# A change to a kernel

A Trainium2 kernel in Tile. Each change is traced through the code before it is run; then its result is given, and at the end why.

## The inputs

From the reference program:

~~~python
D_MODEL = 1024
BATCH = 1
SEQ = 256
DEPTH = 2
GRID_W = 64
CTX_LEN = 256
RWKV_WIDTH = D_MODEL // 2
RWKV_HEAD = 64
RWKV_HEADS = RWKV_WIDTH // RWKV_HEAD
DECAY_LORA = 64
ICLR_LORA = 64
GATE_LORA = 128
CONV_WIDTH = D_MODEL - RWKV_WIDTH
CONV_K = 3
LNX_EPS = 64e-5
DIFF_HEADS = 4
DIFF_HEAD = 64
DIFF_VHEAD = 2 * DIFF_HEAD
DIFF_WIDTH = DIFF_HEADS * DIFF_VHEAD
NA_HEADS = 8
NA_HEAD = 64
NA_WIDTH = NA_HEADS * NA_HEAD
NA_MAX_ROWS = 8
NA_COLS = 16
ROPE_BASE = 10000.0
Q_BLOCK = 128
SUBLN_EPS = 1e-5
N_GROUPS = 4
EXPERTS_PER_GROUP = 4
N_EXPERTS = N_GROUPS * EXPERTS_PER_GROUP
TOP_K_IN_GROUP = 2
D_EXPERT = 512
RMS_EPS = 1e-6
N_EVEN = (DEPTH + 1) // 2
N_ODD = DEPTH // 2
EVEN_WIDTHS = (RWKV_WIDTH, RWKV_WIDTH, RWKV_WIDTH, DECAY_LORA, DECAY_LORA, ICLR_LORA, ICLR_LORA, GATE_LORA, CONV_WIDTH, CONV_WIDTH, CONV_WIDTH)
EVEN_PROJ = sum(EVEN_WIDTHS)
ODD_PROJ = sum(ODD_WIDTHS)
kernel_name = 'hybrid_rwkv7_shortconv_diffattn_natten_hmoe'
F32 = jnp.float32
~~~

The reference program's inputs, by name, type and shape:

~~~text
x: float32 [1, 256, 1024]
c: float32 [1, 1024]
ctx: float32 [1, 256, 1024]
c_ctx: float32 [1024]
ada_w: float32 [2, 1024, 6144]
ada_b: float32 [2, 6144]
norm_g: float32 [2, 2, 1024]
final_g: float32 [1024]
ev_w_in: float32 [1, 1024, 3456]
ev_w_out: float32 [1, 1024, 1024]
ev_decay_w0: float32 [1, 2, 512]
ev_decay_up: float32 [1, 2, 64, 512]
ev_iclr_a0: float32 [1, 2, 512]
ev_iclr_up: float32 [1, 2, 64, 512]
ev_gate_up: float32 [1, 128, 512]
ev_k_k: float32 [1, 512]
ev_k_a: float32 [1, 512]
ev_r_k: float32 [1, 8, 64]
ev_lnx_w: float32 [1, 512]
ev_lnx_b: float32 [1, 512]
ev_conv_w: float32 [1, 3, 512]
od_w_in: float32 [1, 1024, 3072]
od_w_out: float32 [1, 1024, 1024]
od_lambda: float32 [1, 4, 64]
od_subln: float32 [1, 128]
od_rel_bias: float32 [1, 8, 15, 31]
moe_wg: float32 [2, 1024, 4]
moe_bg: float32 [2, 4]
moe_we: float32 [2, 1024, 16]
moe_be: float32 [2, 16]
moe_w1: float32 [2, 16, 1024, 512]
moe_w3: float32 [2, 16, 1024, 512]
moe_w2: float32 [2, 16, 512, 1024]
~~~

## The kernel

This version passes the check below. Parts that the changes do not touch are left out, as marked.

~~~python
import itertools
import math
from contextlib import ExitStack, contextmanager
import numpy as np
import concourse.bass as bass
import concourse.tile as tile
from concourse import mybir
from concourse._compat import with_exitstack
F32 = mybir.dt.float32
F32R = mybir.dt.float32r
BF16 = mybir.dt.bfloat16
I32 = mybir.dt.int32
# ... lines 13 to 15 left out
PSUM = bass.MemoryType.PSUM
DRAM = bass.MemoryType.DRAM
P = 128
D = 1024
# ... lines 20 to 31 left out
def host_consts():
# ... lines 33 to 39 left out
    c[:, C_TRI:C_TRI + 128] = p[:, None] < j[None]
    c[:, C_ONE:C_ONE + 128] = 1.0
    c[:, C_IOTA:C_IOTA + 128] = j[None]
    m = np.arange(64)
    c[:, C_PI:C_PI + 128] = 8 * (p[:, None] % 2) + j[None] // 16 == j[None] % 16
    c[:, C_BM:C_BM + 64] = (p[:, None] % 64) // 16 == m[None] // 16
    c[:, C_SMALL:C_SMALL + 4] = [4, 3, 2, 1]
    c[:, C_SMALL + 4:C_SMALL + 20] = np.arange(16)
# ... lines 48 to 55 stand in the diff
    p = np.arange(P)
    inv = np.float32(10000.0) ** (-np.arange(16, dtype=np.float32) / np.float32(16))
    t = np.arange(L)
    pos = np.stack([t // 64, t % 64]).astype(np.float32)
    ang = pos[(p % 64) // 32] * inv[p % 16][:, None]
    c[:, 0:256] = np.cos(ang)
    c[:, 256:512] = np.where(((p % 32) < 16)[:, None], -np.sin(ang), np.sin(ang))
    c[p, 512 + (p ^ 16)] = 1.0
# ... lines 64 to 77 left out
def host_arrays(x):
    names = ["x", "ctx", "ada_w", "ada_b", "norm_g", "final_g", "ev_w_in", "ev_w_out", "ev_decay_up", "ev_iclr_up",
             "ev_gate_up", "od_w_in", "od_w_out", "od_lambda", "od_subln", "moe_w1", "moe_w3", "moe_w2"]
# ... lines 81 to 90 left out
def tile_kernel(ctx: ExitStack, tc: tile.TileContext, I, out, stage=99, dbg=None):
    nc = tc.nc
    dbg = dbg or {}
    mm, act = nc.tensor.matmul, nc.scalar.activation
    V, G = nc.vector, nc.gpsimd
# ... lines 96 to 98 left out
    cp = ctx.enter_context(tc.tile_pool(name="cp", bufs=1))
    ring0 = ctx.enter_context(tc.tile_pool(name="ring", bufs=NRING))
    slots = [(ring0, "w", NRING, None)] * NRING
    turn = [0]
    halves = {}
    def unit(shape):
# ... lines 105 to 108 left out
        if half == 0:
            halves[tag] = pool.tile([P, 2, D], F32, tag=tag, name="w", bufs=n)
# ... lines 111 to 114 left out
    def psum(**banks):
        es_ps.close()
        psums.clear()
        pp = es_ps.enter_context(tc.tile_pool(name="pp", bufs=1, space=PSUM))
        psums.update({t: (pp, n) for t, n in banks.items()})
    dr = ctx.enter_context(tc.tile_pool(name="dr", bufs=1, space=DRAM))
# ... lines 121 to 127 left out
    def ps(nm, tag="ps"):
        pp, n = psums.get(tag) or psums["ps"]
        return pp.tile([P, 512], F32, tag=tag if tag in psums else "ps", name=nm, bufs=n)
# ... lines 131 to 144 left out
    def split(src, hi, lo):
        for inst in (act(hi, src, AF.Copy), V.tensor_tensor(lo, src, hi.bitcast(F32), op=ALU.subtract)):
            if token[0]:
                inorder(inst, token[0])
# ... lines 149 to 162 left out
    def ada_steps(l, g):
# ... lines 164 to 170 left out
        for k in range(8):
            for h in range(2):
                w = unit([1024])
                c0 = g * 2048 + h * 1024
                nc.sync.dma_start(w, I["ada_w"][l, k * 128:(k + 1) * 128, c0:c0 + 1024])
# ... lines 176 to 178 left out
                if (k, h) != (7, 1):
                    yield
        sb = abt
        V.tensor_tensor(sb, acc, abt, op=ALU.add)
# ... lines 183 to 188 left out
        else:
            for i in range(2):
                nc.gpsimd.dma_start(bass.AP(tensor=adaD.tensor, offset=adaD.offset + (l * 2 + i) * 6144 + g * 2048,
                                            ap=[[512, 4], [1, 512]]), sb[i:128:32])
        yield
    def ada_group(l, g):
        for _ in ada_steps(l, g):
            pass
    def bcast(pool, tag, l, i, v, bufs=1, n=D, off=0, dst=None):
        t = pool.tile([P, n], F32, tag=tag, name=tag, bufs=bufs) if dst is None else dst
        nc.gpsimd.dma_start(t, bass.AP(tensor=adaD.tensor, offset=adaD.offset + (l * 2 + i) * 6144 + v * D + off,
                                       ap=[[0, P], [1, n]]))
        return t
    def token_tile(xs, t):
        return xs[t // 2][:, t % 2, :]
    def norm_T(l, xs, npool, hhi, hlo, tags):
        xn = [cp.tile([P, 2, D], F32, tag=tg, name="xn") for tg in ("x3", "x4")]
        st = npool.tile([P, 4], F32, tag="st", name="st")
        for t in range(4):
            act(token_tile(xn, t), token_tile(xs, t), AF.Square, accum_out=st[:, t:t + 1])
        V.tensor_scalar(st, st, 1.0 / D, 1e-6, op0=ALU.mult, op1=ALU.add)
        act(st, st, AF.Sqrt)
        V.reciprocal(st, st)
        for t in range(4):
            V.tensor_scalar(token_tile(xn, t), token_tile(xs, t), st[:, t:t + 1], None, op0=ALU.mult)
        mcol = npool.tile([P, 2, 8], F32, tag="mcol", name="mcol")
        sc = adaC[:, 2:4, :, :].rearrange("p j m i -> p i (j m)")
        sh = adaC[:, 0:2, :, :].rearrange("p j m i -> p i (j m)")
        gcol = cols[:, PC["ng"] + l * 16:PC["ng"] + l * 16 + 8]
        for i in range(2):
            V.scalar_tensor_tensor(mcol[:, i, :], sc[:, i, :], 1.0, gcol, op0=ALU.add, op1=ALU.mult)
        for k in range(8):
            tp = ps("nT")
            for t in range(4):
                nc.tensor.transpose(tp[:, t * 128:(t + 1) * 128], token_tile(xn, t)[:, k * 128:(k + 1) * 128], ident)
            hf = npool.tile([P, 512], F32, tag=tags[k % 2], name="hf")
            for i in range(2):
                s = slice(256, 512) if i == 0 else slice(0, 256)
# ... lines 227 to 240 stand in the diff
            G.tensor_tensor(sc[i], sc[i], ngb, op=ALU.mult)
            G.tensor_tensor(sc[i], sc[i], ngb, op=ALU.add)
        for t in (2, 3, 0, 1):
            i, c = 1 if t < 2 else 0, slice(t * 128, t * 128 + 128)
            n, s = token_tile(xn, t), st[:, t, 0:1]
# ... lines 246 to 252 stand in the diff
            V.reciprocal(s, s)
            for g in range(2):
                hs = slice(g * 512, g * 512 + 512)
                V.scalar_tensor_tensor(n[:, hs], n[:, hs], s, sh[i][:, hs], op0=ALU.mult, op1=ALU.add)
                tp = ps("nT")
# ... lines 258 to 280 stand in the diff
            order = [(k, a) for k in range(8) for a in range(len(tiles))]
            for k, a in order if h == 0 else sorted(order, key=lambda o: (o[1], o[0])):
                c = slice(a * 128, a * 128 + 128)
                whi, wlo = ws[k]
                mm(accs[a], ohi[:, k, c], whi, start=(k == 0), stop=False)
                mm(accs[a], ohi[:, k, c], wlo, start=False, stop=False)
                mm(accs[a], olo[:, k, c], whi, start=False, stop=(k == 7))
                if k == 7:
                    t = tiles[a]
                    tt = pool.tile([P, 512], F32, tag="wt", name="wt", bufs=2)
                    V.tensor_tensor(tt, accs[a], g1[1 if t < 2 else 0], op=ALU.mult)
                    (G if h == 0 and a % 2 else V).tensor_tensor(token_tile(x1, t)[:, hs], tt, token_tile(x1, t)[:, hs],
                                                                 op=ALU.add)
                    done(a, h)
# ... lines 295 to 297 left out
    def moe(l, tiles, cap, ng, x1, pm, pn, hhi, hlo):
        NT, Z = len(tiles), 14 * cap
        nconds = 2 if l == 0 else 1
        yD = dr.tile([Z + P, D], F32, name="yD") if l == 0 else None
        hD = dr.tile([NT * P, D], F32, name=f"hD{l}")
# ... lines 303 to 311 left out
        nc.gpsimd.dma_start(rt, I["rt"][l])
        wge = rt[:, 0:160].rearrange("p (k n) -> p k n", k=8)
        lg = pm.tile([P, NT, 20], F32, name="lg")
        st = pm.tile([P, NT, 2], F32, name="st2")
        ngb = pn.tile([P, D], F32, tag="hT", name="ngb")
        nc.gpsimd.dma_start(ngb, bass.AP(tensor=I["norm_g"].tensor,
                                         offset=I["norm_g"].offset + (2 * l + 1) * D, ap=[[0, P], [1, D]]))
        sc2 = [bcast(pn, f"sc2{i}", l, i, 4) for i in range(nconds)]
        sh2 = [bcast(pn, f"sh2{i}", l, i, 3) for i in range(nconds)]
        for i in range(nconds):
            V.scalar_tensor_tensor(sc2[i], sc2[i], 1.0, ngb, op0=ALU.add, op1=ALU.mult)
        hold = {}
        def token_norm(a, h):
            t = tiles[a]
            i = 1 if t < 2 else 0
            hs_ = slice(h * 512, h * 512 + 512)
            if h == 0 and a % 2 == 0:
                hold[a // 2] = cp.tile([P, 2, D], F32, tag=("x4", "x3")[a // 2], name="hfs")
            hf, s = hold[a // 2][:, a % 2, :], st[:, a, 0:1]
            act(hf[:, hs_], token_tile(x1, t)[:, hs_], AF.Square, accum_out=st[:, a, h:h + 1])
            V.tensor_tensor(hf[:, hs_], token_tile(x1, t)[:, hs_], sc2[i][:, hs_], op=ALU.mult)
            if h == 0:
                return
            V.tensor_tensor(s, s, st[:, a, 1:2], op=ALU.add)
            V.tensor_scalar(s, s, 1.0 / D, 1e-6, op0=ALU.mult, op1=ALU.add)
# ... lines 337 to 340 left out
            for g in range(2):
                hs_ = slice(g * 512, g * 512 + 512)
# ... lines 343 to 346 left out
            acc2 = ps("rl", "rl")
            hT2 = pn.tile([P, D], F32, tag="hT", name="hT")
            for g in range(2):
                acc = ps("rT", "rT")
# ... lines 351 to 360 left out
        def route():
# ... lines 362 to 411 left out
            def rest():
                g_, s_ = T_([NT, 4], "g_"), T_([NT], "s_")
# ... lines 414 to 426 left out
                for j, f in enumerate((f1, f2)):
                    t16 = T_([NT, 16], f"t16{j}")
                    if l == 0:
# ... lines 430 to 434 left out
                        V.tensor_scalar(ra, ra, float(cap), None, op0=ALU.is_lt)
# ... lines 436 to 446 left out
                V.tensor_scalar(over, rk0, float(cap), None, op0=ALU.is_ge)
                V.tensor_tensor(over, over, comb, op=ALU.mult)
                V.tensor_scalar(cm, cm, float(cap), 16.0, op0=ALU.is_gt, op1=ALU.mult)
                V.tensor_copy(nexp, cm)
            return rest
        def experts(pe, ysb, rest, spare=None):
            N = ng * cap
            NG = 16 // ng
            groups = {}
            def lists(g):
                Pg = pe.tile([P, NT, N] if l == 0 else [P, NT, ng, 2, cap], F32R, tag="Pg", name="Pg")
                iota = cst[:, C_IOTA:C_IOTA + cap]
                for a in range(NT):
                    if l == 1:
                        V.tensor_tensor(Pg[:, a], iota[:, None, None, :].to_broadcast([P, ng, 2, cap]),
                                        rk[:, a, g * ng:(g + 1) * ng, None, None].to_broadcast([P, ng, 2, cap]),
                                        op=ALU.is_equal)
                    elif g == 0 or a % 2:
                        V.tensor_tensor(Pg[:, a].rearrange("p (e c) -> p e c", e=ng),
                                        iota[:, None, :].to_broadcast([P, ng, cap]),
                                        rk[:, a, g * ng:(g + 1) * ng, None].to_broadcast([P, ng, cap]), op=ALU.is_equal)
                    else:
                        for e in range(ng):
                            G.tensor_scalar(Pg[:, a, e * cap:(e + 1) * cap], iota, rk[:, a, g * ng + e:g * ng + e + 1],
                                            None, op0=ALU.is_equal)
                XT = [pe.tile([P, 8, N], dt, tag=f"XT{i}", name="XT", bufs=2)
                      for i, dt in enumerate((F32R, F32R) if l == 0 else (F32,))]
                groups[g] = (Pg, XT)
            def gather(g, k):
# ... lines 476 to 481 left out
                if l == 0:
                    split(acc[:, 0:N], XT[0][:, k], XT[1][:, k])
                else:
                    act(XT[0][:, k], acc[:, 0:N], AF.Copy)
            def start0(e, es_, XT):
                hs = []
                for m in ("moe_w1", "moe_w3"):
                    acc = ps("h", "h")
# ... lines 490 to 497 stand in the diff
                            mm(acc[0:cap, :], XT[0][:, k, es_], whi[:, kk_], start=(k == 0), stop=False)
                            mm(acc[0:cap, :], XT[0][:, k, es_], wlo[:, kk_], start=False, stop=False)
                            mm(acc[0:cap, :], XT[1][:, k, es_], whi[:, kk_], start=False, stop=(k == 7))
                        if hh < 3 or m == "moe_w1":
                            yield
                gg = pe.tile([P, 512], F32, tag="gg", name="gg", bufs=l + 1)
                act(gg[0:cap], hs[0], AF.Silu)
                V.tensor_tensor(gg[0:cap], gg[0:cap], hs[1], op=ALU.mult)
                yield gg
            def finish0(e, gg):
                acc = ps("gT", "gT")
                for f in range(4):
                    nc.tensor.transpose(acc[:, f * cap:(f + 1) * cap], gg[0:cap, f * 128:(f + 1) * 128],
                                        ident[0:cap, 0:cap])
                gT = [pe.tile([P, 4, cap], F32R, tag=f"gT{i}", name="gT", bufs=2) for i in range(2)]
                split(acc[:, 0:4 * cap].rearrange("p (f c) -> p f c", f=4), *gT)
                y = [ps("y0", "y"), ps("y1", "y")]
# ... lines 515 to 528 stand in the diff
                for hh in range(4):
                    ws = [wload(I[m][l, e, hh * 256:(hh + 1) * 256, :], 2, 512) for m in ("moe_w1", "moe_w3")]
                    for kk_ in range(2):
                        k = hh * 2 + kk_
                        for j in range(2):
                            mm(acc[64 * j:64 * j + 64, :], XT[0][:, k, es_], ws[j][:, kk_, :],
                               start=(k == 0), stop=(k == 7))
                    if hh < 3:
                        yield
# ... lines 538 to 540 left out
                yield gg
            def finish1(e, gg):
                acc = ps("gT", "gT")
                for f in range(4):
                    nc.tensor.transpose(acc[:, f * cap:(f + 1) * cap], gg[64:128, f * 128:(f + 1) * 128],
                                        ident[64:128, 64:128])
                gT = pe.tile([P, 4, cap], F32, tag="gT", name="gT", bufs=2)
                act(gT, acc[:, 0:4 * cap].rearrange("p (f c) -> p f c", f=4), AF.Copy)
                y = ps("y0", "y")
                for f in range(4):
                    w = unit([1024])
                    nc.sync.dma_start(w, I["moe_w2"][l, e, f * 128:(f + 1) * 128, :])
                    for h in range(2):
                        mm(y[64 * h:64 * h + 64, :], gT[:, f, :], w[:, h * 512:(h + 1) * 512],
# ... lines 555 to 557 left out
            def beyond(room):
# ... lines 559 to 564 left out
                with tc.For_i(0, n, 1) as e:
                    V.tensor_copy(oc[:, :, None], over[:, :, bass.ds(e, 1)])
                    for a, t in enumerate(tiles):
                        nc.sync.dma_start(hb, hD[a * P:(a + 1) * P, :])
                        for k in range(8):
                            acc = ps("fT", "gT")
# ... lines 571 to 573 left out
                        for f in range(4):
                            for j, m in enumerate(("moe_w1", "moe_w3")):
                                nc.sync.dma_start(wb, I[m][l, bass.ds(e, 1), :, f * 128:(f + 1) * 128]
# ... lines 577 to 584 left out
                            acc = ps("fT", "gT")
                            nc.tensor.transpose(acc[:, 0:128], gb, ident)
                            V.tensor_copy(gTb, acc[:, 0:128])
                            nc.sync.dma_start(w2b, I["moe_w2"][l, bass.ds(e, 1), f * 128:(f + 1) * 128, :]
# ... lines 589 to 591 left out
                        for h in range(2):
                            hs_ = slice(h * 512, (h + 1) * 512)
                            V.scalar_tensor_tensor(hb[:, hs_], y[h], oc[:, a:a + 1], g2[t][:, hs_],
                                                   op0=ALU.mult, op1=ALU.mult)
                            V.tensor_tensor(token_tile(x1, t)[:, hs_], hb[:, hs_], token_tile(x1, t)[:, hs_], op=ALU.add)
            def begin(e):
                g, j = divmod(e, ng)
                return start(e, slice(j * cap, (j + 1) * cap), groups[g][1])
# ... lines 600 to 607 left out
            def add_y(t, hs_, y, tt, eng=V):
                V.tensor_tensor(tt, y, g2[t][:, hs_], op=ALU.mult)
                eng.tensor_tensor(token_tile(x1, t)[:, hs_], tt, token_tile(x1, t)[:, hs_], op=ALU.add)
            def all0():
                zt = ysb[:, 1, :]
                G.memset(zt, 0.0)
                nc.gpsimd.dma_start(yD[Z:Z + P, :], zt)
                rooms = []
                order = [(2, 2), (3, 3), (0, 0), (1, 1)]
                r = slice(0, cap)
                steps = begin(0)
                for e in range(16):
                    g, j = divmod(e, ng)
                    if j == 0 and g + 1 < NG:
                        lists(g + 1)
                    if e == 15:
# ... lines 624 to 630 stand in the diff
                                G.tensor_tensor(token_tile(x1, t), y0, token_tile(x1, t), op=ALU.add)
                    else:
                        for gg in steps:
                            pass
                        token[0] = "last" if e == 14 else None
                        steps = begin(e + 1)
                        next(steps)
                        token[0] = None
                    if e == 13:
# ... lines 640 to 642 left out
                        for i in range(2):
                            acc = ps("PT", "gT")
                            for a in range(NT):
                                one = groups[NG - 1][0][:, a, N - (2 - i) * cap:N - (1 - i) * cap].bitcast(F32)
# ... lines 647 to 653 left out
                    if e < 14:
# ... lines 655 to 657 left out
                        nc.gpsimd.dma_start(yD[e * cap:(e + 1) * cap, :], o[r, :])
                    else:
                        for h in range(2):
                            weighted(y[h], sw[r, e - 14:e - 13], yhi(e - 14, h)[r], ylo(e - 14, h)[r])
                    gather_next(e)
                    if e == 12:
                        for t in [cp.tile([P, 2, D], F32, tag="x3", name="room")] + [
                                pe.tile([P, N * 8 // D, D], F32, tag=f"XT{i}", name="room", bufs=2) for i in range(2)]:
# ... lines 666 to 675 stand in the diff
                    for h in range(2):
                        acc = ps("sc", "h")
                        for i in range(2):
                            mm(acc, PT[r, i, a], yhi(i, h)[r], start=(i == 0), stop=False)
                            mm(acc, PT[r, i, a], ylo(i, h)[r], start=False, stop=(i == 1))
                        hs_ = slice(h * 512, h * 512 + 512)
                        add_y(t, hs_, acc, ysb[:, a % 2, hs_])
            def all1():
                accs = [[ps("ac", "acc") for _ in range(2)] for _ in range(2)]
                def places(g):
                    PT = pe.tile([P, ng, NT, 128], F32R, tag="PT", name="PT", bufs=2)
                    sw = pe.tile([P, ng], F32, tag="sw", name="sw", bufs=2)
                    for j in range(ng):
                        acc = ps("PT", "gT")
                        ones_ = [groups[g][0][:, a, j].rearrange("p i c -> p (i c)").bitcast(F32) for a in range(NT)]
                        for a, one in enumerate(ones_):
                            nc.tensor.transpose(acc[:, a * 128:(a + 1) * 128], one, ident)
                        for a, one in enumerate(ones_):
# ... lines 694 to 699 left out
                for e in range(16):
# ... lines 701 to 707 left out
                    if e < 15:
                        steps = begin(e + 1)
                        next(steps)
# ... lines 711 to 713 left out
                    for a in range(2):
                        for h in range(2):
                            r = slice(64 * h, 64 * h + 64)
# ... lines 717 to 721 left out
                    if e == 12:
                        rooms = []
                        for t in (cp.tile([P, 2, D], F32, tag="x3", name="room"),
                                  pe.tile([P, 2, D], F32, tag="XT0", name="room", bufs=2)):
                            rooms += [t[:, i, :] for i in range(2)]
                        beyond(rooms)
                warm(AF.Sqrt, yhi)
                for a, t in enumerate(tiles):
                    for h in range(2):
                        add_y(t, slice(h * 512, h * 512 + 512), accs[a][h],
# ... lines 732 to 736 left out
            g2t = cp.tile([P, 2, D], F32, tag="x4", name="g2t")
# ... lines 738 to 742 left out
    psum(ps=3, pj=2, lv=2, ad=1)
    ada_group(0, 0)
    es_rw = ctx.enter_context(ExitStack())
    pP = es_rw.enter_context(tc.tile_pool(name="pP", bufs=1))
    rT, kT, vT, kkn = (pP.tile([P, 4, 512], F32, tag=t, name=t) for t in ("rT", "kT", "vT", "kkn"))
# ... lines 748 to 779 left out
    def features(step):
# ... lines 781 to 786 left out
        AR = AR4[step % 4]
# ... lines 788 to 791 left out
        G.tensor_tensor(sw, Lp, sw, op=ALU.subtract)
# ... lines 793 to 808 left out
        for hp in range(2):
# ... lines 810 to 813 left out
    def gram(step):
        AR, BK = st_[step]["AR"], st_[step]["BK"]
        AT = (cp.tile([P, 2, 8, 128], F32, tag="x3", name="AT") if step % 3 == 2 else
              cp.tile([P, 2, 8, 128], F32, tag="x", name="AT", bufs=2))
# ... lines 818 to 831 left out
        for hp in range(2):
# ... lines 833 to 838 left out
    def inverse(step):
        AT = st_[step]["AT"]
        NK, Q = NK2[step % 2], Q3[step % 3]
        xs = dr.tile([8, P, 16], F32, tag="xs", name="xs", bufs=2)
        for hp in range(2):
# ... lines 844 to 847 left out
        for hp in range(2):
# ... lines 849 to 852 left out
        nc.sync.dma_start(X, bass.AP(tensor=xs.tensor, offset=xs.offset, ap=[[256, 64], [0, 2], [1, 256]]))
# ... lines 854 to 868 left out
        nc.sync.dma_start(bass.AP(tensor=xt.tensor, offset=xt.offset + 16384, ap=[[128, 128], [1, 128]]), TT)
# ... lines 870 to 884 left out
        for n, hp, rs in both:
# ... lines 886 to 889 left out
        for n, hp, rs in both:
# ... lines 891 to 894 left out
        for n, hp, rs in both:
            mm(acc[rs, n * 64:(n + 1) * 64], Y[:, n], Q[:, n, hp], start=True, stop=True)
        for hp in range(2):
# ... lines 898 to 900 left out
        for n, hp, rs in both:
# ... lines 902 to 907 left out
        for n, hp, rs in both:
            mm(acc[lo32[hp], n * 32:(n + 1) * 32], Y2[hi32[hp], n], Q[hi32[hp], n, hp, 32:64], start=True, stop=True)
        for hp, r0 in enumerate(lo32):
            act(Q[r0, :, hp, 32:64], v8(acc[r0, 0:256]), AF.Copy)
        st_[step]["Q"] = Q
    def values(step):
        AT = st_[step]["AT"]
        UV = pR2[0].tile([P, 8, 2, 64], F32, tag="UV", name="UV", bufs=2)
        for hp in range(2):
# ... lines 917 to 940 left out
    def chain(step):
# ... lines 942 to 951 left out
        for n, hp, rs, cs in both:
# ... lines 953 to 956 left out
        if step < 7:
# ... lines 958 to 960 left out
            S = pR2[0].tile([P, 512], F32, tag="S", name="S", bufs=2)
            src = acc
            if step > 0:
                V.tensor_tensor(S, acc, S0, op=ALU.add)
                src = S
# ... lines 966 to 969 left out
        for n, hp, rs, cs in both:
# ... lines 971 to 980 left out
    with ExitStack() as es:
        pA = es.enter_context(tc.tile_pool(name="pA", bufs=1))
        hh = [pA.tile([P, 4, 512], F32R, name=f"hh{i}") for i in range(3)]
        hh.append(pP.tile([P, 4, 512], F32R, tag="y", name="hh3"))
# ... lines 985 to 990 left out
        def proj(c0, n, evac):
# ... lines 992 to 994 left out
            for i in range(n):
                acc = ps("pj", "pj")
                for h in range(2):
                    whi = pA.tile([P, 4, 128], F32R, tag="whi", name="whi", bufs=3)
                    wlo = pA.tile([P, 4, 128], F32R, tag="wlo", name="wlo", bufs=3)
# ... lines 1000 to 1021 left out
        act(kkn, kkn, AF.Exp, scale=-0.5)
# ... lines 1023 to 1026 left out
        AR4.append(cp.tile([P, 8, 2, 128], F32, tag="x4", name="AR"))
# ... lines 1028 to 1057 left out
        for _ in ahead:
# ... lines 1059 to 1063 left out
    psum(ps=2, pc=2, y=1, lv=1, vt=1, ad=1)
    pR2.append(es_r2.enter_context(tc.tile_pool(name="pR2", bufs=1)))
    yT = pP.tile([P, 4, 512], F32, tag="y", name="yT")
    ahead = itertools.chain(ada_steps(1, 1), ada_steps(1, 2))
    Q3.append(pR2[0].tile([P, 8, 2, 64], F32, name="Q2"))
# ... lines 1069 to 1072 left out
    AR4.append(pR2[0].tile([P, 8, 2, 128], F32, name="AR3"))
# ... lines 1074 to 1093 left out
    def readout(half):
        hs = slice(half * 256, half * 256 + 256)
        v2 = lambda a: a.rearrange("p (q t) -> p q t", q=2)
        ts = []
        for g in range(2):
            qs = slice(2 * g, 2 * g + 2)
            acc = ps("mu")
            for q in range(2):
                mm(acc[:, q * 256:(q + 1) * 256], BO, yT[:, 2 * g + q, hs], start=True, stop=True)
            V.scalar_tensor_tensor(yT[:, qs, hs], v2(acc), -1.0 / 64, yT[:, qs, hs], op0=ALU.mult, op1=ALU.add)
            t1 = pR1.tile([P, 512], F32, tag=("Lp", "E2")[g], name="t1")
            act(v2(t1), yT[:, qs, hs], AF.Square)
# ... lines 1106 to 1108 left out
            ts.append((qs, t1, acc))
# ... lines 1110 to 1113 left out
        for qs, t1, acc in ts:
            y = yT[:, qs, hs]
            G.tensor_tensor(v2(t1), v2(t1), rT[:, qs, hs], op=ALU.mult)
            V.tensor_tensor(y, y, v2(t1), op=ALU.mult)
            V.tensor_tensor(y, y, kT[:, qs, hs], op=ALU.add)
    for step in range(8):
# ... lines 1120 to 1130 left out
        for _ in range(5):
            next(ahead, None)
# ... lines 1133 to 1137 left out
    lmb = cp.tile([P, 4, 64], F32, name="lmb")
    nc.scalar.dma_start(lmb, bass.AP(tensor=I["od_lambda"].tensor, offset=I["od_lambda"].offset,
                                     ap=[[0, P], [1, 256]]))
    lam = cp.tile([P, 2], F32, name="lam")
# ... lines 1142 to 1146 left out
    V.tensor_scalar(lam[:, 0:1], lam[:, 0:1], -LI, None, op0=ALU.add)
    slb = cp.tile([P, P], F32, name="slb")
    nc.scalar.dma_start(slb, bass.AP(tensor=I["od_subln"].tensor, offset=I["od_subln"].offset, ap=[[0, P], [1, P]]))
    V.tensor_scalar(slb, slb, 1.0 - LI, None, op0=ALU.mult)
    skew = dr.tile([8, 7, 64, 127], F32, name="skew")
    for h in range(8):
        nc.gpsimd.dma_start(skew[h], bass.AP(tensor=I["relb"].tensor, offset=I["relb"].offset + (h * 15 + 4) * 127,
                                             ap=[[127, 7], [0, 64], [1, 127]]))
# ... lines 1155 to 1160 stand in the diff
        x1 = [cp.tile([P, 2, D], F32, tag="x", name="x1", bufs=2) for _ in range(2)]
        for i, nm in enumerate(("ctx", "x")):
            nc.gpsimd.dma_start(x1[i], I[nm][0].rearrange("(t p) d -> p t d", p=P))
        ohi = pO.tile([P, 8, 512], F32R, name="ohi")
        olo = pO.tile([P, 8, 512], F32R, name="olo")
        for j in range(4):
            cv = pO.tile([P, 512], F32, tag="cv", name="cv", bufs=1)
            nc.scalar.dma_start(cv, cvD[:, j, :])
            split(cv, ohi[:, 4 + j, :], olo[:, 4 + j, :])
            split(yT[:, j, :], ohi[:, j, :], olo[:, j, :])
# ... lines 1171 to 1177 stand in the diff
            nc.sync.dma_start(dbg["x1"][:, 2 * i:2 * i + 2, :], x1[i])
    if stage <= 3:
        return
    psum(ps=1, h=3, ga=1, gT=1, y=2)
    with tc.tile_pool(name="pe0", bufs=1) as pe:
        ysb = pP.tile([P, 2, D], F32, tag="y", name="ysb")
        with more_ring(*[(pe, "w", 3, None)] * 3):
            def spare():
                a, b, c = (pP.tile([P, 4, 512], F32R, tag=t, name="spare") for t in ("vT", "kkn", "rT"))
# ... lines 1187 to 1196 stand in the diff
            nc.sync.dma_start(dbg["x2"][:, 2 * i:2 * i + 2, :], x1[i])
    if stage <= 4:
        return
    Wd = I["od_w_in"][0]
    es_m = ctx.enter_context(ExitStack())
    pm = es_m.enter_context(tc.tile_pool(name="pm1", bufs=1))
    mhi = pm.tile([P, 2, D], F32R, name="mhi")
    pX = es_m.enter_context(tc.tile_pool(name="pX", bufs=1))
    def xtile(shape, dt=F32):
        return pX.tile([P] + shape, dt, tag="w", name="xw", bufs=NX)
    es_n = ctx.enter_context(ExitStack())
    pB = es_n.enter_context(tc.tile_pool(name="pB", bufs=1))
    nqT = pB.tile([P, 4, 256], F32, name="nqT")
    nkT = pB.tile([P, 4, 512], F32, name="nkT")
    nv = pB.tile([P, 4, 512], F32, name="nv")
    ohi = pB.tile([P, 8, 256], F32R, name="ohi1")
    olo = pB.tile([P, 8, 256], F32R, name="olo1")
    def transpose4(src, dst):
        acc = ps("t4", "t4")
# ... lines 1216 to 1244 stand in the diff
                acc = ps("pj", "pj")
                for k in range(8):
                    mm(acc[:, 0:n], whi[:, k, :], khi[k][:, 512 - n:], start=(k == 0), stop=False)
                    mm(acc[:, 0:n], whi[:, k, :], klo[k][:, 512 - n:], start=False, stop=False)
                    mm(acc[:, 0:n], wlo[:, k, :], khi[k][:, 512 - n:], start=False, stop=(k == 7))
                evac(i, acc)
        def proj_tok(c0, dst):
# ... lines 1252 to 1259 stand in the diff
                    for t in range(4):
                        c = slice(t * 128, t * 128 + 128)
                        mm(accs[t], khi[k][:, c], whi[:, kk_], start=(k == 0), stop=False)
                        mm(accs[t], khi[k][:, c], wlo[:, kk_], start=False, stop=False)
                        mm(accs[t], klo[k][:, c], whi[:, kk_], start=False, stop=(k == 7))
            for t in range(4):
                act(dst(t), accs[t], AF.Copy)
# ... lines 1267 to 1283 stand in the diff
        for qt in range(2):
            qs = slice(qt * 128, qt * 128 + 128)
            ob = pA.tile([P, 512], F32, tag="ob", name="ob", bufs=2)
            for h in range(4):
                es_ = []
                sm = pA.tile([P, 4], F32, tag="sm", name="sm", bufs=4)
                for m in range(2):
                    rs = slice(64 * m, 64 * m + 64)
# ... lines 1292 to 1295 left out
                    e_ = pA.tile([P, 512], F32, tag=f"e{m}", name=f"e{m}", bufs=2)
                    act(e_, acc, AF.Exp, scale=0.125, bias=sm[:, m:m + 1], accum_out=sm[:, 2 + m:3 + m])
                    es_.append(e_)
# ... lines 1299 to 1302 left out
                wT = pA.tile([P, 4, 128], F32, tag="wT", name="wT", bufs=2)
                transpose4(es_[0], wT)
                oacc = ps("do", "t4")
                for k in range(4):
                    mm(oacc[:, 0:128], wT[:, k, :], dv[:, k, h * 128:(h + 1) * 128],
                       start=(k == 0), stop=(k == 3))
                act(ob[:, h * 128:(h + 1) * 128], oacc[:, 0:128], AF.Copy)
            ss = pA.tile([P, 4], F32, tag="ss", name="ss", bufs=2)
            sq = pA.tile([P, 512], F32, tag="wT", name="sq", bufs=2)
            for h in range(4):
                act(sq[:, h * 128:(h + 1) * 128], ob[:, h * 128:(h + 1) * 128], AF.Square, accum_out=ss[:, h:h + 1])
            V.tensor_scalar(ss, ss, 1.0 / 128, 1e-5, op0=ALU.mult, op1=ALU.add)
            act(ss, ss, AF.Sqrt)
            V.reciprocal(ss, ss)
# ... lines 1317 to 1330 stand in the diff
            pTs = []
# ... lines 1332 to 1342 stand in the diff
                    sm = pT.tile([P, 2], F32, tag="sn", name="sn", bufs=4)
                    V.tensor_reduce(sm[:, 0:1], s_, axis=AX, op=ALU.max)
                    V.tensor_scalar(sm[:, 0:1], sm[:, 0:1], -1.0, None, op0=ALU.mult)
# ... lines 1346 to 1360 stand in the diff
            split(nT, ohi[:, 4 + q, :], olo[:, 4 + q, :])
        psum(ps=1, wo=2, rT=2, rl=1)
# ... lines 1363 to 1372 stand in the diff
    if stage <= 5:
        return
    psum(ps=1, acc=4, h=2, y=1)
    with tc.tile_pool(name="pe1", bufs=1) as pe:
        fg = cp.tile([P, 2, D], F32, tag="x", name="fg", bufs=2)[:, 0, :]
        nc.scalar.dma_start(fg, bass.AP(tensor=I["final_g"].tensor, offset=I["final_g"].offset, ap=[[0, P], [1, D]]))
        with more_ring(*[(pe, "w", NE1, None)] * NE1):
# ... lines 1380 to 1382 left out
    es_rw.close()
    st = cp.tile([P, 2, 2], F32, name="stf")
    sq = cp.tile([P, 2, D], F32, tag="x3", name="sq")
    for t in range(2):
        xt_, s = x1[1][:, t, :], st[:, t, 0:1]
        for h in range(2):
            hs = slice(h * 512, h * 512 + 512)
            act(sq[:, t, hs], xt_[:, hs], AF.Square, accum_out=st[:, t, h:h + 1])
            (V if h else G).tensor_tensor(xt_[:, hs], xt_[:, hs], fg[:, hs], op=ALU.mult)
        V.tensor_tensor(s, s, st[:, t, 1:2], op=ALU.add)
        V.tensor_scalar(s, s, 1.0 / D, 1e-6, op0=ALU.mult, op1=ALU.add)
        act(s, s, AF.Sqrt)
        V.reciprocal(s, s)
        for h in range(2):
            hs = slice(h * 512, h * 512 + 512)
            if h:
                act(xt_[:, hs], xt_[:, hs], AF.Copy, scale=s)
            else:
                V.tensor_scalar(xt_[:, hs], xt_[:, hs], s, None, op0=ALU.mult)
            (nc.sync if h else nc.scalar).dma_start(out[t * P:(t + 1) * P, hs], xt_[:, hs])
def kernel(**inputs):
# ... lines 1404 to 1406 left out
    arrays, I = {}, {}
    for name, a in host_arrays({k: np.asarray(v) for k, v in inputs.items()}).items():
        arrays[f"in_{name}_dram"] = a
        I[name] = nc.dram_tensor(f"in_{name}_dram", a.shape, mybir.dt.from_np(a.dtype), kind="ExternalInput").ap()
    o = nc.dram_tensor("out_0_dram", (1, L, D), F32, kind="ExternalOutput").ap()
    with tile.TileContext(nc) as tc:
        tile_kernel(tc, I, o[0])
    return _run(nc, [arrays], core_ids=[0]).results[0]["out_0_dram"]
~~~

## The check

Each version is built for the chip and then run in the instruction-level simulator with its race detector on. The run must end, and the outputs must be finite and agree with the reference within bounds. A version can fail by a data race, a semaphore race, a deadlock, NaN or inf, wrong values, a read of memory that it has not written, or a refusal by the build. The simulator fills memory that was never written with NaN and refuses most reads of bytes that still belong to an earlier tile. Tile gives a tile its slot at its first write; tiles of one tag take their slots in the order in which the code first writes them, while other ready work may be reordered; a deadlock over slots is found when the kernel is built.

## Change 1, to the kernel above

~~~diff
--- before.py
+++ after.py
@@ -48,8 +48,7 @@
     return c
 NRING = 5
 NX = 3
-NW1 = 6
-NE1 = 9
+NE1 = 3
 NC1 = 704
 def host_consts1():
     c = np.zeros((P, NC1), np.float32)
@@ -227,14 +226,13 @@
                 act(hf[:, s], tp[:, s], AF.Identity, scale=mcol[:, i, k:k + 1], bias=sh[:, i, k:k + 1])
             split(hf, hhi[k], hlo[k])
         return xn
-    def norm_T1(x, npool, khi, klo):
-        st = npool.tile([P, 4, 2], F32, name="st")
-        xn = [cp.tile([P, 2, D], F32, tag=tg, name="xn") for tg in ("x3", "x4")]
-        ngb = xn[0][:, 1, :]
+    def norm_T1(x, pool, khi, klo):
+        st = pool.tile([P, 4, 2], F32, name="st")
+        xn = [cp.tile([P, 2, D], F32, tag=tg, name="xn") for tg in ("x4", "x3")]
+        ngb = xn[1][:, 1, :]
         nc.scalar.dma_start(ngb, bass.AP(tensor=I["norm_g"].tensor, offset=I["norm_g"].offset + 2 * D,
                                          ap=[[0, P], [1, D]]))
-        sc, sh = [[t[:, i, :] for i in range(2)] for t in (npool.tile([P, 2, D], F32, tag=tg, name=tg, bufs=2)
-                                                           for tg in ("XT0", "XT1"))]
+        sc, sh = [[pW.tile([P, D], F32, tag=tg, name=tg, bufs=3) for i in range(2)] for tg in ("whi", "wlo")]
         for i in range(2):
             bcast(None, None, 1, i, 1, dst=sc[i])
             bcast(None, None, 1, i, 0, dst=sh[i])
@@ -246,7 +244,7 @@
             for h in range(2):
                 hs = slice(h * 512, h * 512 + 512)
                 act(n[:, hs], token_tile(x, t)[:, hs], AF.Square, accum_out=st[:, t, h:h + 1])
-                G.tensor_tensor(n[:, hs], token_tile(x, t)[:, hs], sc[i][:, hs], op=ALU.mult)
+                (V if h else G).tensor_tensor(n[:, hs], token_tile(x, t)[:, hs], sc[i][:, hs], op=ALU.mult)
             V.tensor_tensor(s, s, st[:, t, 1:2], op=ALU.add)
             V.tensor_scalar(s, s, 1.0 / D, 1e-6, op0=ALU.mult, op1=ALU.add)
             act(s, s, AF.Sqrt)
@@ -258,23 +256,21 @@
                 for k in range(4):
                     nc.tensor.transpose(tp[:, k * 128:(k + 1) * 128], n[:, (4 * g + k) * 128:(4 * g + k + 1) * 128], ident)
                 split(tp.rearrange("p (k t) -> p k t", k=4), khi[g][:, :, c], klo[g][:, :, c])
-        return xn
-    def out_proj(l, Wo, tiles, pool, ohi, olo, x1, done, late=None):
+            if t == 3:
+                yield xn
+        yield
+    def split_tiles():
+        return (pW.tile([P, 2, 512], F32R, tag=t, name=t, bufs=3) for t in ("whi", "wlo"))
+    def out_proj(l, Wo, tiles, pool, ohi, olo, x1, done, late):
         for h in range(2):
             hs = slice(h * 512, h * 512 + 512)
             g1 = [bcast(pool, f"g1{i}", l, i, 2, n=512, off=h * 512) for i in range(2 if l == 0 else 1)]
             ws = []
             for kh in range(4):
                 w = wload(Wo[kh * 256:(kh + 1) * 256, hs], 2, 512)
-                for kk_ in range(2):
-                    k = 2 * kh + kk_
-                    if late and h and k > 3:
-                        whi, wlo = late(k)
-                    else:
-                        whi, wlo = (pool.tile([P, 512], F32R, tag=t, name=t, bufs=NW1 if late else 8)
-                                    for t in ("whi", "wlo"))
-                    split(w[:, kk_, :], whi, wlo)
-                    ws.append((whi, wlo))
+                whi, wlo = late if (h, kh) == (1, 3) else split_tiles()
+                split(w, whi, wlo)
+                ws += [(whi[:, i], wlo[:, i]) for i in range(2)]
             if h:
                 warm(AF.Sqrt, ws[-1][0])
             accs = [ps("wo", "wo") for _ in tiles]
@@ -490,8 +486,7 @@
                     hs.append(acc[0:cap, :])
                     for hh in range(4):
                         w = wload(I[m][l, e, hh * 256:(hh + 1) * 256, :], 2, 512)
-                        whi = pe.tile([P, 2, 512], F32R, tag="whi", name="whi", bufs=3)
-                        wlo = pe.tile([P, 2, 512], F32R, tag="wlo", name="wlo", bufs=3)
+                        whi, wlo = split_tiles()
                         split(w, whi, wlo)
                         for kk_ in range(2):
                             k = hh * 2 + kk_
@@ -515,14 +510,12 @@
                 for f in range(4):
                     w = unit([1024])
                     nc.sync.dma_start(w, I["moe_w2"][l, e, f * 128:(f + 1) * 128, :])
-                    whi = pe.tile([P, 1024], F32R, tag="whi", name="w2hi", bufs=3)
-                    wlo = pe.tile([P, 1024], F32R, tag="wlo", name="w2lo", bufs=3)
-                    split(w, whi, wlo)
+                    whi, wlo = split_tiles()
+                    split(w.rearrange("p (h c) -> p h c", h=2), whi, wlo)
                     for h in range(2):
-                        hs_ = slice(h * 512, (h + 1) * 512)
-                        mm(y[h][0:cap, :], gT[0][:, f, :], whi[:, hs_], start=(f == 0), stop=False)
-                        mm(y[h][0:cap, :], gT[0][:, f, :], wlo[:, hs_], start=False, stop=False)
-                        mm(y[h][0:cap, :], gT[1][:, f, :], whi[:, hs_], start=False, stop=(f == 3))
+                        mm(y[h][0:cap, :], gT[0][:, f, :], whi[:, h], start=(f == 0), stop=False)
+                        mm(y[h][0:cap, :], gT[0][:, f, :], wlo[:, h], start=False, stop=False)
+                        mm(y[h][0:cap, :], gT[1][:, f, :], whi[:, h], start=False, stop=(f == 3))
                 return [y[h][0:cap, :] for h in range(2)]
             def start1(e, es_, XT):
                 acc = ps("h", "h")
@@ -624,7 +617,7 @@
                         for n, gg in enumerate(steps):
                             if n > 2:
                                 a, t = order[n - 3]
-                                y0, y1 = rooms[2 * a:2 * a + 2]
+                                y0, y1 = rooms[2 * (n - 3):2 * (n - 3) + 2]
                                 inorder(act(y0, y0, AF.Copy, scale=wk[:, 0, a:a + 1]))
                                 inorder(V.scalar_tensor_tensor(y0, y1, wk[:, 1, a:a + 1], y0, op0=ALU.mult, op1=ALU.add))
                                 inorder(V.tensor_tensor(y0, y0, g2[t], op=ALU.mult))
@@ -666,10 +659,10 @@
                             rooms += [t[:, i, :] for i in range(t.shape[1])]
                         beyond(rooms)
                     if e == 13:
-                        for a, t in order:
+                        for n, (a, t) in enumerate(order):
                             for j in range(2):
                                 nc.gpsimd.indirect_dma_start(
-                                    out=rooms[2 * a + j], out_offset=None, in_=yD,
+                                    out=rooms[2 * n + j], out_offset=None, in_=yD,
                                     in_offset=bass.IndirectOffsetOnAxis(ap=idx[:, j, a:a + 1], axis=0))
                 warm(AF.Sqrt, yhi(1, 1)[r])
                 for a, t in order:
@@ -1155,6 +1148,7 @@
     es_r2.close()
     es_r1.close()
     psum(ps=1, wo=4, rT=2, rl=1)
+    pW = es_rw.enter_context(tc.tile_pool(name="pW", bufs=1))
     es_m = ctx.enter_context(ExitStack())
     pm = es_m.enter_context(tc.tile_pool(name="pm0", bufs=1))
     with tc.tile_pool(name="pO", bufs=1) as pO:
@@ -1171,7 +1165,8 @@
         hh = [pP.tile([P, 2, D], F32R, tag=t, name="hh") for t in ("vT", "kkn", "rT", "kT")]
         hhi, hlo = ([hh[2 * i + a // 2][:, a % 2, :] for a in range(4)] for i in range(2))
         token_norm, route, experts = moe(0, [0, 1, 2, 3], 96, 4, x1, pm, pO, hhi, hlo)
-        out_proj(0, I["ev_w_out"][0], [0, 1, 2, 3], pO, ohi, olo, x1, token_norm)
+        out_proj(0, I["ev_w_out"][0], [0, 1, 2, 3], pO, ohi, olo, x1, token_norm,
+                 [pO.tile([P, 2, 512], F32R, name=f"late{i}") for i in range(2)])
         rest = route()
     if "x1" in dbg:
         for i in range(2):
@@ -1187,10 +1182,6 @@
                 return (lambda i, h: a[:, 2 * i + h]), (lambda i, h: b[:, 2 * i + h]), \
                     c[:, 0:2, :].rearrange("p i (a t) -> p i a t", a=4)
             experts(pe, ysb, rest, spare)
-        psum(ps=2, pj=4, t4=2)
-        kt = [[pP.tile([P, 4, 512], F32R, tag=t, name=t) for t in tags] for tags in (("rT", "kT"), ("vT", "kkn"))]
-        khi, klo = ([t[k // 4][:, k % 4, :] for k in range(8)] for t in kt)
-        xn = norm_T1(x1, pe, *kt)
     es_m.close()
     if "x2" in dbg:
         for i in range(2):
@@ -1216,29 +1207,24 @@
         for k in range(4):
             nc.tensor.transpose(acc[:, k * 128:(k + 1) * 128], src[:, k * 128:(k + 1) * 128], ident)
         act(dst, acc.rearrange("p (k q) -> p k q", k=4), AF.Copy)
+    psum(ps=2, pj=4, t4=2)
     with ExitStack() as es:
         pA = es.enter_context(tc.tile_pool(name="pA1", bufs=1))
         dqT = xtile([4, 256])
         dkT = [xtile([2, 512]) for _ in range(2)]
         dv = pP.tile([P, 4, 512], F32, tag="y", name="dv")
-        Bm = [t.rearrange("p a (h r c) -> p (a h) r c", r=4, c=64) for t in xn]
+        kt = [[pP.tile([P, 4, 512], F32R, tag=t, name=t) for t in tags] for tags in (("rT", "kT"), ("vT", "kkn"))]
+        khi, klo = ([t[k // 4][:, k % 4, :] for k in range(8)] for t in kt)
+        norm = norm_T1(x1, pA, *kt)
+        xn = next(norm)
         c1 = pA.tile([P, NC1], F32, name="c1")
         nc.scalar.dma_start(c1, I["cst1"])
-        for qt in range(2):
-            for rl in range(2):
-                for rk_ in range(4):
-                    src = bass.AP(tensor=skew.tensor, offset=skew.offset + (rk_ - 2 * qt - rl + 3) * 64 * 127 + 63,
-                                  ap=[[126, 64], [7 * 64 * 127, 8], [1, 64]])
-                    nc.gpsimd.dma_start(Bm[qt][64 * rl:64 * rl + 64, :, rk_, :], src)
-            G.tensor_tensor(Bm[qt].rearrange("p h r c -> p (h r) c"), Bm[qt].rearrange("p h r c -> p (h r) c"),
-                            c1[:, 640:704][:, None, :].to_broadcast([P, 32, 64]), op=ALU.add)
         def proj1(c0, n, evac):
             for i in range(4):
                 if i % 2 == 0:
                     ws = [wload(Wd[h * 512:(h + 1) * 512, c0 + i * 128:c0 + i * 128 + 256], 4, 256)
                           for h in range(2)]
-                whi = pA.tile([P, 8, 128], F32R, tag="whi", name="whi", bufs=2)
-                wlo = pA.tile([P, 8, 128], F32R, tag="wlo", name="wlo", bufs=2)
+                whi, wlo = (t.rearrange("p a (k f) -> p (a k) f", f=128) for t in split_tiles())
                 for h in range(2):
                     split(ws[h][:, :, (i % 2) * 128:(i % 2 + 1) * 128], whi[:, 4 * h:4 * h + 4, :],
                           wlo[:, 4 * h:4 * h + 4, :])
@@ -1252,8 +1238,7 @@
             accs = [ps("pv", "pj") for _ in range(4)]
             for h in range(4):
                 w = wload(Wd[h * 256:(h + 1) * 256, c0:c0 + 512], 2, 512)
-                whi = pA.tile([P, 2, 512], F32R, tag="whi", name="vhi", bufs=2)
-                wlo = pA.tile([P, 2, 512], F32R, tag="wlo", name="vlo", bufs=2)
+                whi, wlo = split_tiles()
                 split(w, whi, wlo)
                 for kk_ in range(2):
                     k = 2 * h + kk_
@@ -1267,17 +1252,28 @@
         def rope(x):
             acc = ps("rp", "t4")
             mm(acc[:, 0:256], c1[:, 512:640], x, start=True, stop=True)
-            t = pA.tile([P, 256], F32, tag="rt_", name="rt_", bufs=2)
+            t = pA.tile([P, 256], F32, tag="rt_", name="rt_", bufs=1)
             V.tensor_tensor(t, acc[:, 0:256], c1[:, 256:512], op=ALU.mult)
             V.tensor_tensor(x, x, c1[:, 0:256], op=ALU.mult)
             V.tensor_tensor(x, x, t, op=ALU.add)
         def ev_dq(i, acc):
             act(dqT[:, i, :], acc[:, 0:256], AF.Copy)
             rope(dqT[:, i, :])
+            if i == 1:
+                next(norm)
         def ev_dk(i, acc):
             act(dkT[i // 2][:, i % 2, :], acc, AF.Copy)
             rope(dkT[i // 2][:, i % 2, 256:512])
         proj1(0, 256, ev_dq)
+        Bm = [t.rearrange("p a (h r c) -> p (a h) r c", r=4, c=64) for t in xn]
+        for qt in range(2):
+            for rl in range(2):
+                for rk_ in range(4):
+                    src = bass.AP(tensor=skew.tensor, offset=skew.offset + (rk_ - 2 * qt - rl + 3) * 64 * 127 + 63,
+                                  ap=[[126, 64], [7 * 64 * 127, 8], [1, 64]])
+                    nc.gpsimd.dma_start(Bm[qt][64 * rl:64 * rl + 64, :, rk_, :], src)
+            G.tensor_tensor(Bm[qt].rearrange("p h r c -> p (h r) c"), Bm[qt].rearrange("p h r c -> p (h r) c"),
+                            c1[:, 640:704][:, None, :].to_broadcast([P, 32, 64]), op=ALU.add)
         proj1(1536, 256, lambda i, acc: act(nqT[:, i, :], acc[:, 0:256], AF.Copy))
         proj1(512, 512, ev_dk)
         proj_tok(1024, lambda t: dv[:, t, :])
@@ -1317,14 +1313,15 @@
             for h in range(4):
                 hs = slice(h * 128, (h + 1) * 128)
                 V.scalar_tensor_tensor(ob[:, hs], ob[:, hs], ss[:, h:h + 1], slb, op0=ALU.mult, op1=ALU.mult)
-            oT = pA.tile([P, 4, 128], F32, tag="oT", name="oT", bufs=1)
+            oT = pA.tile([P, 4, 128], F32, tag="wT", name="oT", bufs=2)
             transpose4(ob, oT)
             split(oT, ohi[:, 0:4, qs], olo[:, 0:4, qs])
         proj1(2048, 512, lambda i, acc: act(nkT[:, i, :], acc, AF.Copy))
         proj_tok(2560, lambda t: nv[:, t, :])
     es_x = ctx.enter_context(ExitStack())
     es_x.enter_context(more_ring(*[(pX, "w", NX, None)] * NX,
-                                 *[(pP, tag, 1, h) for tag in ("rT", "kT", "vT", "kkn", "y") for h in range(2)]))
+                                 *[(pP, tag, 1, h) for tag in ("rT", "kT", "vT", "kkn", "y") for h in range(2)],
+                                 *[(pW, t, 3, None) for t in ("whi", "wlo") for _ in range(3)]))
     psum(ps=3, t4=2, no=1, wo=2)
     with tc.tile_pool(name="pT", bufs=1) as pT:
         for q in range(4):
@@ -1332,11 +1329,14 @@
             for hp in range(2):
                 h = 2 * q + hp
                 rs = slice(64 * hp, 64 * hp + 64)
+                s2 = pW.tile([P, 2, 512], F32, tag="whi", name="s_", bufs=3)
+                pTt = pW.tile([P, 2, 4, 128], F32, tag="wlo", name="pTt", bufs=3)
+                pTs.append(pTt)
                 for qt in range(2):
                     qs = slice(qt * 128, qt * 128 + 128)
                     acc = ps("ns")
                     mm(acc, nqT[rs, q, qs], nkT[rs, q, :], start=True, stop=True)
-                    s_ = pT.tile([P, 512], F32, tag="whi", name="s_", bufs=NW1)
+                    s_ = s2[:, qt]
                     act(s_[:, 0:256], acc[:, 0:256], AF.Copy, scale=0.125)
                     V.scalar_tensor_tensor(s_[:, 256:512], acc[:, 256:512], 0.125,
                                            Bm[qt][:, h].rearrange("p r c -> p (r c)"), op0=ALU.mult, op1=ALU.add)
@@ -1346,15 +1346,13 @@
                     act(s_, s_, AF.Exp, bias=sm[:, 0:1], accum_out=sm[:, 1:2])
                     V.reciprocal(sm[:, 1:2], sm[:, 1:2])
                     V.tensor_scalar(s_, s_, sm[:, 1:2], None, op0=ALU.mult)
-                    pTt = pT.tile([P, 4, 128], F32, tag="wlo", name="pTt", bufs=NW1)
-                    transpose4(s_, pTt)
-                    pTs.append(pTt)
+                    transpose4(s_, pTt[:, qt])
             acc_o = ps("no", "no")
             for qt in range(2):
                 for k in range(4):
                     for hp in range(2):
                         mm(acc_o[64 * hp:64 * hp + 64, qt * 128:qt * 128 + 128],
-                           nv[:, k, (2 * q + hp) * 64:(2 * q + hp) * 64 + 64], pTs[2 * hp + qt][:, k, :],
+                           nv[:, k, (2 * q + hp) * 64:(2 * q + hp) * 64 + 64], pTs[hp][:, qt, k, :],
                            start=(k == 0), stop=(k == 3))
             nT = pT.tile([P, 256], F32, tag="nT", name="nT", bufs=2)
             act(nT, acc_o[:, 0:256], AF.Copy)
@@ -1363,10 +1361,8 @@
         mlo = cp.tile([P, 2, D], F32R, tag="x3", name="mlo")
         token_norm, route, experts = moe(1, [2, 3], 64, 4, x1, pm, pT, [mhi[:, a, :] for a in range(2)],
                                          [mlo[:, a, :] for a in range(2)])
-        lt = [pB.tile([P, 4, 512], F32R, tag=t, name="wlate") for t in ("nkT", "nv")]
-        def late(k):
-            return tuple(t[:, k - 4, :] for t in lt)
-        out_proj(1, I["od_w_out"][0], [2, 3], pT, ohi, olo, x1, token_norm, late)
+        out_proj(1, I["od_w_out"][0], [2, 3], pT, ohi, olo, x1, token_norm,
+                 [pB.tile([P, 2, 512], F32R, tag=t, name="late") for t in ("nqT", "nkT")])
         rest = route()
     es_n.close()
     dump("x3", x1[1])
~~~

### Trace

1. Hunks in diff order.
- Constants: NW1 goes, NE1 9 to 3.
- `norm_T1` becomes a generator: `xn` on tags x4, x3; `ngb` in `xn[1][:, 1, :]`; `sc`/`sh` in pW tags whi/wlo, bufs=3; half of the multiplies move to V.
- `split_tiles` gives one [P,2,512] F32R pair from pW. `out_proj` uses it, with `late` for (h,kh)=(1,3).
- `start0`/`finish0` take pairs from pW.
- `rooms` is indexed by position in `order`, at the gather and at the use.
- pW opens in `es_rw` before `pm0`; two `late` tiles in pO.
- norm and its PSUM layout move out of pe0 into the pA1 scope.
- Bm's loads move behind `proj1(0, …)`; proj1/proj_tok use pW; `rt_` bufs=1; oT shares tag wT.
- The `es_x` ring gains six pW entries; the attention's `s_`/`pTt` become pW tiles; `late` of layer 1 sits in pB tags nqT, nkT.

2. Generator trips. The loop is `for t in (2, 3, 0, 1)`, then `if t == 3: yield xn`, then a final `yield`. `xn = next(norm)` runs t=2,3; `if i == 1: next(norm)` runs t=0,1 and stops at the last yield. proj1 runs four values of i, so i==1 comes once. No StopIteration.

3. Does proj1(0) read columns not yet written? With n=256 the operand is `khi[k][:, 512 - n:]`, columns 256:512, which are t=2,3. The later 512-wide `proj1(512, 512, …)` and `proj_tok` are emitted after t=0,1. Closed.

4. `ngb` occupies token 3's place in x3. It is read only by the two G operations per i, before the loop; token 3's Square then writes it, and Tile orders that write after those reads. xn[0] on x4 is first written at t=0, after layer 0's g2t is finished. The DMA of c1 is emitted before the first `rope`. Bm views xn and is filled after `proj1(0…)`, when the transposes of all four tokens are emitted, so the loads follow those reads. Closed.

5. Slots of tag whi there: sc0, sc1, whi(i=0), whi(i=1), whi(i=2), and likewise sh0, sh1 on wlo. Three slots: i=0 takes the third. i=1 needs a release: sc0 and sh0 serve i=0 conditions, which are t=2,3, emitted before. So i=1 gets that slot without needing t=0,1. sc1/sh1 are read at `next(norm)`, emitted before whi(i=2) and not depending on it. Had the order been 0,1 first, the result would have been the same. No cycle.

6. `out_proj`, h=0: kh=0..3 want four pairs from three slots. The matmul order for h=0 is `(k, a)` with k outer, so pair 0 ends after k=0,1 over all tiles, and these matmuls need only pair 0 and the accumulators (wo=4 or 2, one per tile). Pair 3 then enters. No cycle. h=1: the order is sorted by tile, so tile 0 needs k=0..7 while tile 1 still holds every pair. Three pairs sit in pW, and the fourth is `late`: exactly enough. `ws += [(whi[:, i], wlo[:, i]) …]` gives k = 2·kh+i, as before.

7. Suspicion: in layer 1 the weight ring also lists pW slots. If the load for kh=2 or kh=3 at h=1 took a whi slot, three slots would hold q0, q1 and that load, and the split into q2 could not start: a deadlock. Loads in `out_proj` number 2·4 = 8. The list is five ring0 entries, three of pX, ten halves, then six of pW last. Starting at the head, the eight loads use ring0 and pX; starting at the added entries, they use pX and five halves. Neither reaches pW. The start of `turn` is in lines left out. The halves of pP need half 0 before half 1 (`if half == 0: halves[tag] = …`), which suggests an aligned start. This is not settled by a printed line; the risk remains but is small.

8. Layer 1 experts: `start1` and `finish1` use raw weights and no `split_tiles`, so in that phase pW belongs to the ring alone. Ring count: 18+9 before, 24+3 now, both 27.

9. `late` in layer 1: nqT is [4,256] F32, 4096 bytes; [2,512] F32R is 4096 bytes; nkT is 8192. Their last readers are the q-loop's matmuls, earlier than out_proj. The pO tiles have distinct names late0 and late1. Written whole by `split` before the matmul. Closed.

10. Expert splits: `w.rearrange("p (h c) -> p h c", h=2)` gives [P,2,512], and `whi[:, h]` equals the old columns h·512. proj1's view `p a (k f) -> p (a k) f` has f=128: strides 512 and 128 with four k merge into 8×128. F32R is still produced by `split`. Closed.

11. Attention: s2 and pTt are two per q from three slots. pTs[hp][:, qt, k, :] matches the old 2·hp+qt. q=1, hp=1 waits for q=0's tiles, s2 freed by q=0's transposes and pTt by q=0's `acc_o` matmuls, which are emitted before. `transpose4(s_, pTt[:, qt])` writes [P,4,128]. Each s_ half is wholly written (0:256 by act, 256:512 by V). No cycle, no unwritten read.

12. Rooms: N=384, so 384·8//1024 = 3; 2+3+3 = 8 entries. Gather n writes 2n, 2n+1 for n=0..3, and the use reads `2 * (n - 3)` with `order[n - 3]`: the same token. Last index 7. Closed.

13. Tag wT: wT, sq, oT with two slots. sq's last access is the Square, before oT; oT is freed by its split. `rt_` with one buffer only serialises ropes. Closed.

14. PSUM: `psum(ps=2, pj=4, t4=2)` is 8 banks, set before norm's `ps("nT")`. V reads at most one PSUM input in each changed line; G's changed multiply is on SBUF only. DVE's two SBUF inputs start at partition 0.

15. Space. pO: old 2·8·2048 = 32768 bytes; now 8192 late + 24576 pW = 32768. pe0: 24576 moved. pT: 2·6·2048 = 24576 moved. pe1: six fewer 4 KiB units against pW's 24576. pA1: +24576 −16384 −1024 (rt_) −2048 (oT) +32 = +5152 bytes. The whole total cannot be formed from the printed lines, so a build refusal there stays a possibility.

16. Weighing. No race, unwritten read or wrong index was found. The remaining risks are pA1's 5152 bytes and the ring's start position. The riskiest new access is sc/sh sharing pW with proj1's pairs, closed because sc1/sh1 are read at `next(norm)`, emitted before whi(i=2) and not depending on it. A pass is forecast.

Verdict before the run: it passes the check (chance of passing: 78 in 100).

### Result

The version passed the check.

## Why change 1 passed

A near version deadlocked:

~~~text
DeadlockException: Deadlock detected!
Tile w_11293 (needed by I-11294, InstDMACopy from kernel.py::139) is waiting for a slot of tag 'rT' of pool 'pP' (bufs=1); all of that tag's slots are held by rT_9186.
Tile w_11315 (needed by I-11316, InstDMACopy from kernel.py::545) is waiting for a slot of tag 'vT' of pool 'pP' (bufs=1); all of that tag's slots are held by vT_9188.
Tile w_11308 (needed by I-11309, InstDMACopy from kernel.py::545) is waiting for a slot of tag 'kT' of pool 'pP' (bufs=1); all of that tag's slots are held by kT_9187.
[cut]
~~~

From that version to this one:

~~~diff
--- before.py
+++ after.py
@@ -1208,4 +1208,5 @@
             nc.tensor.transpose(acc[:, k * 128:(k + 1) * 128], src[:, k * 128:(k + 1) * 128], ident)
         act(dst, acc.rearrange("p (k q) -> p k q", k=4), AF.Copy)
+    psum(ps=2, pj=4, t4=2)
     with ExitStack() as es:
         pA = es.enter_context(tc.tile_pool(name="pA1", bufs=1))
@@ -1259,9 +1260,10 @@
             act(dqT[:, i, :], acc[:, 0:256], AF.Copy)
             rope(dqT[:, i, :])
+            if i == 1:
+                next(norm)
         def ev_dk(i, acc):
             act(dkT[i // 2][:, i % 2, :], acc, AF.Copy)
             rope(dkT[i // 2][:, i % 2, 256:512])
         proj1(0, 256, ev_dq)
-        next(norm)
         Bm = [t.rearrange("p a (h r c) -> p (a h) r c", r=4, c=64) for t in xn]
         for qt in range(2):
~~~

The easiest place to break was the PSUM layout for the projections after layer 0's experts. The change drops `psum(ps=2, pj=4, t4=2)` from the `pe0` scope and sets it again before `pA1`.

The near version lacks that line, so `psum(ps=1, h=3, ga=1, gT=1, y=2)` stays in force. By `psums.get(tag) or psums["ps"]`, "pj" and "t4" then share the single `ps` bank. `proj_tok` opens four accumulators together. Its last weight pair, `h`=3, needs one of three pW slots. The first pair stays held until accs[1] to accs[3] use it; those wait for accs[0]'s bank, and accs[0] needs the fourth pair. This cycle follows from the code whatever the order.

The part of the message that is shown names only downstream waits: `w_11293`, `w_11315` and `w_11308` want the slots of `rT_9186`, `vT_9188` and `kT_9187`. Likely these are khi/klo, which unfinished projections never release; the message is cut, and the part shown does not name the accumulators.

With `pj=4` each accumulator has a bank, so pairs retire in order. Moving `next(norm)` alone was not run; the printed code shows no cycle that needs it, since proj1's pairs can alternate in the two slots that sc1 does not hold.

On a chip. No chip run of this version is shown, and a pass in the simulator leaves that open.

The trace in hindsight. The forecast holds. Step 14 decided most: it placed `psum(ps=2, pj=4, t4=2)` before the first use and counted 2+4+2 = 8 banks. It did not follow `proj_tok`'s four accumulators, the use that makes `pj=4` necessary. Step 5 guarded the `norm` order, which the near version does not show to be the cause.

No conclusion is found false, but one detail of step 7 is: a load for `kh`=3 is first written after q2's split, so in a whi slot it would wait behind q0, q1 and q2 and could not keep q2 out; only a load for `kh`=2 could do that. Recounted: 24576−16384−1024−2048+32 = 5152 bytes in step 15, eight loads in step 7, eight rooms in step 12.

Step 7 rested on left-out lines for the ring's start, and step 15's total could not be formed. The pass settles both for the check: the build had space and met no slot cycle.

To carry over. When a change moves a phase out of a scope that also set its PSUM layout, check which layout is then in force, and count the accumulators open together against the banks their tag, or its fallback, gives.
